# A change to a kernel

A Trainium2 kernel in Tile for eight cores. Each change is traced through the code before it is run; then its result is given, and at the end why.

## The inputs

From the reference program:

~~~python
D_MODEL = 1024
BATCH = 1
SEQ = 256
DEPTH = 2
HEAD_DIM = 64
ROPE_THETA = 10000.0
NORM_EPS = 1e-6
QUERY_BLOCK = 128
A_Q_HEADS = 8
A_KV_HEADS = 2
A_WINDOW = 128
B_HEADS = 8
C_HEADS = 8
C_PATTERNS = ((128, 1), (512, 4), (2048, 16))
D_HEADS = 8
MOBA_BLOCK = 256
MOBA_TOPK = 3
MOBA_Q_CHUNK = 16
PEER_HEADS = 8
PEER_N_KEYS = 128
PEER_N_EXPERTS = PEER_N_KEYS * PEER_N_KEYS
PEER_TOPK = 16
PEER_D_KEY = 256
PEER_TOKEN_CHUNK = 128
N_EVEN = (DEPTH + 1) // 2
N_ODD = DEPTH // 2
AB_IN = (A_Q_HEADS + 2 * A_KV_HEADS + 3 * B_HEADS) * HEAD_DIM
AB_OUT = (A_Q_HEADS + B_HEADS) * HEAD_DIM
CD_IN = 3 * (C_HEADS + D_HEADS) * HEAD_DIM
CD_OUT = (C_HEADS + D_HEADS) * HEAD_DIM
kernel_name = 'hybrid_swa_stick_dilated_moba_peer'
_drawn_inputs = setup_float32
def setup_float32(seed: int = 0) -> dict:
    key = jax.random.key(0)
    ks = jax.random.split(key, 21)
    D = D_MODEL
    def nrm(k, shape, scale):
        return jax.random.normal(k, shape, jnp.float32) * scale
    return {
        'x': nrm(ks[0], (BATCH, SEQ, D), 1.0),
        'c': nrm(ks[1], (BATCH, D), 1.0),
        'ada_w': nrm(ks[2], (DEPTH, D, 6 * D), 0.5 * D ** -0.5),
        'ada_b': nrm(ks[3], (DEPTH, 6 * D), 0.02),
        'norm_mix_g': 1.0 + nrm(ks[4], (DEPTH, D), 0.02),
        'norm_ffn_g': 1.0 + nrm(ks[5], (DEPTH, D), 0.02),
        'w_in_ab': nrm(ks[6], (N_EVEN, D, AB_IN), D ** -0.5),
        'w_out_ab': nrm(ks[7], (N_EVEN, AB_OUT, D), AB_OUT ** -0.5),
        'sinks_a': nrm(ks[8], (N_EVEN, A_Q_HEADS), 1.0),
        'qnorm_a': 1.0 + nrm(ks[9], (N_EVEN, HEAD_DIM), 0.02),
        'knorm_a': 1.0 + nrm(ks[10], (N_EVEN, HEAD_DIM), 0.02),
        'w_in_cd': nrm(ks[11], (N_ODD, D, CD_IN), D ** -0.5),
        'w_out_cd': nrm(ks[12], (N_ODD, CD_OUT, D), CD_OUT ** -0.5),
        'qnorm_c': 1.0 + nrm(ks[13], (N_ODD, HEAD_DIM), 0.02),
        'knorm_c': 1.0 + nrm(ks[14], (N_ODD, HEAD_DIM), 0.02),
        'qnorm_d': 1.0 + nrm(ks[15], (N_ODD, HEAD_DIM), 0.02),
        'knorm_d': 1.0 + nrm(ks[16], (N_ODD, HEAD_DIM), 0.02),
        'peer_wq': nrm(ks[17], (DEPTH, D, PEER_HEADS * PEER_D_KEY), D ** -0.5),
        'peer_subkeys': nrm(ks[18], (DEPTH, 2, PEER_N_KEYS, PEER_D_KEY // 2), (PEER_D_KEY // 2) ** -0.5),
        'peer_u': nrm(ks[19], (DEPTH, PEER_N_EXPERTS, D), D ** -0.5),
        'peer_v': nrm(ks[20], (DEPTH, PEER_N_EXPERTS, D), 1.0),
    }
def setup_float32(seed=0):
    import zlib
    import numpy as np
    out = dict(_drawn_inputs(seed))
    spreads = {}
    factors = {'norm_mix_g': 2.89,
     'sinks_a': 4.446,
     'qnorm_a': 6.495,
     'knorm_a': 5.92,
     'qnorm_c': 8.0,
     'knorm_c': 8.0,
     'qnorm_d': 8.0,
     'knorm_d': 8.0}
    for name, (base, spread) in spreads.items():
        noise = np.random.default_rng([zlib.crc32(name.encode()), seed]).standard_normal(out[name].shape)
        drawn = base * np.exp(spread * noise) if base else spread * noise
        out[name] = jnp.asarray(drawn.astype(out[name].dtype))
    for name, factor in factors.items():
        out[name] = (out[name] * factor).astype(out[name].dtype)
    return out
def setup_inputs():
    return {k: jnp.asarray(v).astype(jnp.bfloat16) for k, v in setup_float32(0).items()}
~~~

## The kernel

This version passes the check below. Parts that the changes do not touch are left out, as marked.

~~~python
import ml_dtypes
import numpy as np
import concourse.bass as bass
from concourse import mybir
F32 = mybir.dt.float32
BF = mybir.dt.bfloat16
I32 = mybir.dt.int32
ACT = mybir.ActivationFunctionType
ALU = mybir.AluOpType
AX = mybir.AxisListType
NPBF = ml_dtypes.bfloat16
GROUPS = [list(range(8))]
NEG = -1.0e9
EPS = 1e-6
# ... lines 15 to 25 left out
def _consts():
# ... lines 27 to 36 left out
    ma = lay(np.where((d >= 0) & (d <= 127), 0.0, NEG), 0.0)
# ... lines 38 to 46 left out
    cb = np.concatenate(
        [np.eye(128), np.ones((128, 128)), ma, mch.astype(np.float64), mcl, md, ms,
# ... lines 49 to 64 left out
def kernel(tc, ins, outs):
# ... lines 66 to 75 left out
    with ExitStack() as es:
        cst = es.enter_context(tc.tile_pool(name="cst", bufs=1))
        wts = es.enter_context(tc.tile_pool(name="wts", bufs=1))
        work = es.enter_context(tc.tile_pool(name="work", bufs=1))
        psp = es.enter_context(tc.tile_pool(name="psp", bufs=1, space=bass.MemoryType.PSUM))
# ... lines 81 to 85 left out
        def ps(dt=F32, n=512):
            return psp.tile([128, n], dt, name="mm", tag="mm", bufs=3)
        def pa(dt=F32, n=512):
            return psp.tile([128, n], dt, name="pa", tag="pa", bufs=3)
        def va():
            return psp.tile([128, 512], F32, name="va", tag="va", bufs=2)
        def wt(shape, dt, name, bufs=1, tag=None):
            return work.tile(shape, dt, name=name, tag=tag or name, bufs=bufs)
        big = []
        def bulk(out, in_):
            ins_ = dma(out=out, in_=in_)
            if len(big) >= 3:
                tc.add_manual_dep(ins_.ins, big[-3].ins.name,
                                  mybir.DependencyInfo(mybir.DependencyClass.Sync, mybir.DependencyReason.DATA),
                                  reason="few bulk loads in flight")
            big.append(ins_)
# ... lines 102 to 110 left out
        cond_i = cst.tile([128, 8], BF, name="cond_i")
        dma(out=cond_i[:], in_=ins["c"].rearrange("o (p k) -> (o p) k", p=128))
        ada = [None, None]
        asrc = [ins["ada_w"][l].rearrange("(p k) n -> p k n", p=128) for l in range(2)]
# ... lines 115 to 117 left out
        def load_ada1(h):
            a = wts.tile([128, 4, 768], BF, name="ada1", tag="ada1", bufs=1)
            for k in range(0, 4, 2):
                bulk(a[:, k : k + 2, :], asrc[1][:, 4 * h + k : 4 * h + k + 2, :])
            return a
        ident_t = cst.tile([128, 128], BF, name="ident")
        dma(out=ident_t[:], in_=ca_d[:])
        ident = ident_t[:]
        prm = cst.tile([48, 128], BF, name="prm")
        for i, nm in enumerate(("norm_mix_g", "norm_ffn_g")):
            dma(out=prm[16 * i : 16 * i + 16, :], in_=ins[nm].rearrange("l (r p) -> (l r) p", p=128))
        dma(out=prm[32:44, :], in_=ins["ada_b"].rearrange("l (b p) -> (l b) p", p=128))
        xn = work.tile([128, 2, 1024], BF, name="xn", tag="oall", bufs=2)
        dma(out=xn[:], in_=ins["x"].rearrange("o (i t) d -> t (o i) d", t=128))
        cf = cst.tile([128, cfn.shape[1]], F32, name="cf")
# ... lines 133 to 137 left out
        sel = cst.tile([128, 8], F32, name="sel")
        dma(out=sel[:], in_=e8_d[bass.ds(pid, 1), :].to_broadcast([128, 8]))
        win = [None, None]
        def load_win(l):
            win[l] = wts.tile([128, 8, 6, 64], BF, name="win", tag="win", bufs=1)
            if l == 0:
                w = ins["w_in_ab"][0]
                offs = [pid * 64, 768 + pid * 64, 512 + (pid // 4) * 64, 1280 + pid * 64,
                        640 + (pid // 4) * 64, 1792 + pid * 64]
            else:
                w = ins["w_in_cd"][0]
# ... lines 149 to 154 left out
        gq = cst.tile([128, 6, 64], BF, name="gq")
        for i, nm in enumerate(("qnorm_a", "knorm_a", "qnorm_c", "knorm_c", "qnorm_d", "knorm_d")):
            dma(out=gq[:, i, :], in_=ins[nm][0:1, :].to_broadcast([128, 64]))
        xo = cst.tile([128, 2, 128], BF, name="xo")
        dma(out=xo[:], in_=ins["x"].rearrange("o (i t) d -> t (o i) d", t=128)[:, :, bass.ds(pid * 128, 128)])
        cb = cst.tile([128, cbn.shape[1] - 256], BF, name="cb")
# ... lines 161 to 165 left out
        m_a, m_ch, m_cl, m_d, m_s, _ = take(386), take(386), take(386), take(386), take(384), take(128)
        iota8 = take(1024).rearrange("p (i t) -> p i t", t=8)
        sink = cst.tile([128, 1], BF, name="sink")
        with nc.allow_non_contiguous_dma(reason="one sink value"):
            dma(out=sink[:], in_=ins["sinks_a"][0:1, bass.ds(pid, 1)].to_broadcast([128, 1]))
        wout = [None, None]
        wq = [None, None]
        sk = cst.tile([128, 4, 128], BF, name="sk")
        def load_wout(l):
            wout[l] = wts.tile([128, 8, 128], BF, name="wout", tag="wout", bufs=1)
            w = ins["w_out_ab" if l == 0 else "w_out_cd"][0]
# ... lines 177 to 179 left out
        def load_wq(l):
            wq[l] = wts.tile([128, 8, 256], BF, name="wq", tag="wq", bufs=1)
            s = ins["peer_wq"][l].rearrange("(k p) n -> p k n", p=128)
            for k in range(0, 8, 4):
                bulk(wq[l][:, k : k + 4], s[:, k : k + 4])
        ci = cst.tile([128, 256], I32, name="ci")
        usrc = [ins["peer_u"][l].rearrange("(i e) d -> e i d", e=128) for l in range(2)]
        vsrc = [ins["peer_v"][l].rearrange("(i e) d -> e i d", e=128) for l in range(2)]
        V = {}
        UT = [None, None]
        def load_u(l):
            UT[l] = wts.tile([128, 16, 8, 128], BF, name="UT", tag="UT", bufs=1)
            for i in range(16):
                bulk(UT[l][:, i].rearrange("p k e -> p (k e)"), usrc[l][:, i, :])
        def load_v(l, h):
# ... lines 195 to 207 stand in the diff
        mean1 = cst.tile([128, 1], F32, name="mean1")
        dve.memset(mean1[:], 1.0 / 1024)
        ones2 = cst.tile([2, 128], F32, name="ones2")
        dve.memset(ones2[:], 1.0)
        cond = cst.tile([128, 8], F32, name="cond")
        dve.tensor_scalar(cond[:], cond_i[:], -80.0, None, ALU.max)
        act.activation(cond[:], cond[:], ACT.Exp, scale=-1.0)
        dve.tensor_scalar_add(cond[:], cond[:], 1.0)
        dve.reciprocal(cond[:], cond[:])
        dve.tensor_mul(cond[:], cond[:], cond_i[:])
        condb = cst.tile([128, 8, 2], BF, name="condb")
        dve.tensor_copy(condb[:, :, 0], cond[:])
        dve.tensor_sub(condb[:, :, 1], cond[:], condb[:, :, 0])
# ... lines 221 to 227 stand in the diff
        def mods_part(p, a, k0):
            for k in range(a.shape[1]):
                for b in range(6):
                    last = pe.matmul(p[:, 2 * b : 2 * b + 2], a[:, k, 128 * b : 128 * b + 128], condb[:, k0 + k, :],
                                     start=(k == 0 and b == 0), stop=(k == a.shape[1] - 1), skip_group_check=True)
            return last
        def mods(l, p, first=None):
            if l == 0:
                pt = ps(BF, 1024)
                pe.transpose(pt[:, 0:44], prm[0:44, :], ident[0:44, 0:44])
                dve.tensor_copy(prmT[:, 0:44], pt[:, 0:44])
            m = cst.tile([128, 6], F32, name=f"mods{l}")
            dve.reduce_sum(m[:], p[:, 0:12].rearrange("p (j a) -> p j a", a=2), axis=AX.X)
            if first is not None:
                dve.tensor_add(m[:], m[:], first[:])
            dve.tensor_add(m[:], m[:], prmT[:, 32 + 6 * l : 38 + 6 * l])
            ma = cst.tile([128, 8, 6], F32, name=f"mall{l}")
            allgather(ma[:], m[:], "R p f -> S p R f", "m")
            mvl = cst.tile([128, 6, 8], F32, name=f"mv{l}")
            dve.tensor_copy(mvl[:], ma[:].rearrange("p r f -> p (r f)").rearrange("p (j r) -> p j r", j=6))
            for i, j in enumerate((1, 4)):
                g = prmT[:, 16 * i + 8 * l : 16 * i + 8 * l + 8]
                dve.scalar_tensor_tensor(mvl[:, j], mvl[:, j], 1.0, g, ALU.add, ALU.mult)
            mv.append(mvl)
        def own_mods(l):
            mvl = mv[l]
            tmp = cst.tile([128, 6, 8], F32, name=f"mt{l}")
            dve.tensor_mul(tmp[:], mvl[:], sel[:].unsqueeze(1).to_broadcast([128, 6, 8]))
            ow = cst.tile([128, 6], F32, name=f"own{l}")
            dve.reduce_sum(ow[:], tmp[:], axis=AX.X)
            own.append(ow)
        p = ps()
        mods_part(p, ada0, 0)
        mods(0, p)
# ... lines 262 to 264 left out
        ssx = cst.tile([128, 2], F32, name="ssx")
        for t in range(2):
            act.activation(xbuf[:, 2048 + 1024 * t : 3072 + 1024 * t], xn[:, t], ACT.Square, scale=1.0 / 32, accum_out=ssx[:, t : t + 1])
            rsqrt(ssx[:, t : t + 1], ssx[:, t : t + 1])
            dve.tensor_scalar_mul(xr2[:, t], xn[:, t], ssx[:, t : t + 1])
        for t in range(2):
            for r4 in range(2):
                p = pa()
                for r in range(4):
                    c0 = (4 * r4 + r) * 128
                    pe.transpose(p[:, 128 * r : 128 * r + 128], xr2[:, t, c0 : c0 + 128], identf)
                (act.copy if r4 % 2 else dve.tensor_copy)(xrT[:, 4 * r4 : 4 * r4 + 4, 128 * t : 128 * t + 128],
                                                          p[:].rearrange("p (r t) -> p r t", r=4))
        xin = []
        for t in range(2):
            xa = wt([128, 8, 264], BF, f"xa{t}")
            h32 = work.tile([128, 8, 128], F32, name="h32", tag="oa", bufs=2)
            xv = xrT[:, :, 128 * t : 128 * t + 128]
            for r in range(8):
                dve.tensor_scalar(h32[:, r], xv[:, r], mv[0][:, 1, r : r + 1], mv[0][:, 0, r : r + 1], ALU.mult, ALU.add)
                if r % 4 == 3:
                    act.copy(xa[:, r - 3 : r + 1, 0:128], h32[:, r - 3 : r + 1])
                    dve.tensor_sub(xa[:, r - 3 : r + 1, 128:256], h32[:, r - 3 : r + 1], xa[:, r - 3 : r + 1, 0:128])
            xin.append(xa)
        vpads = []
        for dt in (F32, BF):
            vp = cst.tile([128, 2, 2, 128], dt, name=f"vpad{len(vpads)}")
            pool.memset(vp[:], 0.0)
# ... lines 293 to 312 stand in the diff
        dma(out=ci[:], in_=ci_d[:, 0:256])
        load_u(0)
        ada1 = load_ada1(0)
# ... lines 316 to 334 stand in the diff
            dve.tensor_copy(s2[:, :, 0], mv[l][:, j])
            dve.tensor_sub(s2[:, :, 1], mv[l][:, j], s2[:, :, 0])
            return s2
        def bias_in(l):
            s2 = shift_parts(l, 0, f"shm{l}")
            p = ps()
            for k in range(8):
                pe.matmul(p[0:2, 0:384], s2[:, k, :], win[l][:, k].rearrange("p j n -> p (j n)"), start=(k == 0), stop=(k == 7))
            r2 = cst.tile([2, 384], F32, name="binr")
            act.copy(r2[:], p[0:2, 0:384])
            p = ps()
            pe.matmul(p[:, 0:384], ones2[:], r2[:], start=True, stop=True)
            b = cst.tile([128, 384], F32, name=f"bin{l}")
            act.copy(b[:], p[:, 0:384])
            return b
        def bias_query(l):
            s2 = shift_parts(l, 3, f"shf{l}")
            p = ps()
            for i in range(2):
                for k in range(8):
                    pe.matmul(p[:, 2 * i : 2 * i + 2], wq[l][:, k, 128 * i : 128 * i + 128], s2[:, k, :],
                              start=(k == 0), stop=(k == 7))
            qb = cst.tile([128, 2], F32, name=f"qb{l}")
            dve.reduce_sum(qb[:], p[:, 0:4].rearrange("p (i a) -> p i a", a=2), axis=AX.X)
            p = ps()
            for i in range(2):
                qbb = wt([128, 128], F32, "qbb", 2)
                dve.tensor_copy(qbb[:], qb[:, i : i + 1].to_broadcast([128, 128]))
                pe.matmul(p[:, 128 * i : 128 * i + 128], qbb[:], skT[:, 2 * l + i], start=True, stop=True)
            b = cst.tile([128, 256], F32, name=f"bq{l}")
            act.copy(b[:], p[:, 0:256])
            return b
        def softmax_scores(l, t, qT, kT, masks):
            n = 128 * (t + 1)
            nk = n + 1 - l
            s = pa()
            pe.matmul(s[:, 0:n], qT, kT[:, 0:n], start=True, stop=False, skip_group_check=True)
            for i, m in enumerate(masks):
                pe.matmul(s[:, 0:nk], ident, m[:, 129 * t : 129 * t + nk], start=False, stop=(i == len(masks) - 1), skip_group_check=True)
            return s
        def softmax_probs(l, t, g, s, dt):
            idn = identf if dt == F32 else ident
            n = 128 * (t + 1)
            nk = n + 1 - l
            nm = wt([128, 1], F32, "nm", 2)
            l_ = wt([128, 1], F32, "l", 2)
            pf = wt([128, 257], F32, "pf", 2)
            pb = wt([128, 256], dt, f"pb{l}", 2, "pb")
            pT = wt([128, 256], dt, f"pT{l}", 2, "pT")
            p = pa(dt, 512)
            dve.tensor_reduce(nm[:], s[:, 0:nk], AX.X, ALU.max, negate=True)
            act.activation(pf[:, 0:nk], s[:, 0:nk], ACT.Exp, bias=nm[:], accum_out=l_[:])
            dve.reciprocal(l_[:], l_[:])
            dve.tensor_scalar_mul(pb[:, 0:n], pf[:, 0:n], l_[:])
            for j in range(t + 1):
                pe.transpose(p[:, 128 * j : 128 * j + 128], pb[:, 128 * j : 128 * j + 128], idn)
            (act.copy if g else dve.tensor_copy)(pT[:, 0:n], p[:, 0:n])
            return pT
        def stick_scores(t, qT, kT):
            z = pa()
            n = 128 * (t + 1)
            for j in range(t + 1):
                pe.matmul(z[:, 128 * j : 128 * j + 128], kT[:, 128 * j : 128 * j + 128], qT, start=(j == 0), stop=False, skip_group_check=True)
            pe.matmul(z[:, 0:n], ident, m_s[:, 128 * t : 128 * t + n], start=False, stop=True, skip_group_check=True)
            return z
        def stick_probs(t, z):
            n = 128 * (t + 1)
            e = wt([128, 256], F32, "ze", 2, "pf")
            act.activation(e[:, 0:n], z[:, 0:n], ACT.Abs)
            zr = wt([128, 256], F32, "zr", 2, "pb")
            dve.tensor_scalar(zr[:, 0:n], z[:, 0:n], 0.0, None, ALU.max)
            act.activation(e[:, 0:n], e[:, 0:n], ACT.Exp, scale=-1.0)
            act.activation(e[:, 0:n], e[:, 0:n], ACT.Ln, bias=onet[:])
            dve.tensor_add(zr[:, 0:n], e[:, 0:n], zr[:, 0:n])
            pe.matmul(z[:, 0:n], tri, zr[:, 0:n], start=False, stop=(t == 0), skip_group_check=True)
            if t:
                pe.matmul(z[:, 0:128], nones, zr[:, 128:256], start=False, stop=True, skip_group_check=True)
            wT = wt([128, 256], F32, "wT", 2, "pT")
            act.activation(wT[:, 0:n], z[:, 0:n], ACT.Exp)
# ... lines 414 to 424 stand in the diff
            for a in range(2):
                nn = 384 if l == 0 or a == 0 else 256
                for k in range(8):
                    last_in[l, t] = pe.matmul(p[:, 0:nn], xa[:, k, 128 * a : 128 * a + 128], w[:, k, 0:nn],
                                              start=(k == 0 and a == 0), stop=(k == 7 and a == 1), skip_group_check=True)
            vdst = vpad[:, t].rearrange("p g n -> p (g n)").rearrange("p (a n) -> p a n", n=64)[:, 0:4:3, :]
            if l == 0:
                pv = p[:, 0:256].rearrange("p (q g n) -> p q g n", q=2, g=2)
                act.mul(qkb[:, 0, 1], pv[:, 0, 1], 0.125)
                act.copy(qkb[:, 1, 1], pv[:, 1, 1])
                xq = pv[:, :, 0:1]
            else:
                xqt = wt([128, 256], F32, "xqt", 2)
                dve.scalar_tensor_tensor(xqt[:], p[:, 0:256], rstd[:], bias[:, 0:256], ALU.mult, ALU.add)
                xq = xqt[:].rearrange("p (q g n) -> p q g n", q=2, g=2)
            sq = wt([128, 2, H, 64], F32, f"xsq{l}", 2, "xsq")
            act.activation(sq[:], xq, ACT.Square, scale=0.125)
            ss = wt([128, 2 * H], F32, f"ss{l}", 2)
            dve.reduce_sum(ss[:], sq[:].rearrange("p q g n -> p (q g) n"), axis=AX.X)
            rsqrt(ss[:], ss[:])
            xs = wt([128, 2, H, 64], F32, f"xs{l}", 2, "xs")
            dve.tensor_mul(xs[:], xq, ss[:].rearrange("p (q g) -> p q g", q=2).unsqueeze(3).to_broadcast([128, 2, H, 64]))
            tb = wt([128, 2, H, 64], F32, f"tb{l}", 2, "tb")
            dve.tensor_mul(tb[:, :, :, 0:32], xs[:, :, :, 32:64], rs[l][:, t, :, :, 0:32])
            dve.tensor_mul(tb[:, :, :, 32:64], xs[:, :, :, 0:32], rs[l][:, t, :, :, 32:64])
            ta = wt([128, 2, H, 64], F32, f"ta{l}", 2, "xsq")
            dve.tensor_mul(ta[:], xs[:], rc[l][:, t])
            dve.tensor_add(qkb[:, :, 0:H], ta[:], tb[:])
            if l == 0:
                act.copy(vdst, p[:, 256:384].rearrange("p (g n) -> p g n", g=2))
# ... lines 455 to 460 stand in the diff
                    pe.transpose(p[0:64, 128 * qk : 128 * qk + 128], qkb[:, qk, g], identf)
                if t == 0:
                    kTs[l, g] = wt([64, 256], F32, f"kT{g}")
                q = wt([64, 128], F32, f"qT{g}", 2)
                (dve.tensor_copy if g == 0 else act.copy)(q[:], p[0:64, 0:128])
                (act.copy if g == 0 else dve.tensor_copy)(kTs[l, g][:, 128 * t : 128 * t + 128], p[0:64, 128:256])
# ... lines 467 to 480 stand in the diff
                    last_pv[l, t] = pe.matmul(p[:, 0:128], vpad[:, j, g], P[:, 128 * j : 128 * j + 128],
                                              start=(g == 0 and j == 0), stop=(g == 1 and j == t), skip_group_check=True)
            n = 2 if l == 0 else 1
            oT = wt([128, n, 128], BF, f"oT{l}{t}")
            act.copy(oT[:, 0], p[:, 0:128])
            if l == 0:
# ... lines 487 to 493 stand in the diff
            for r in range(8):
                for a in range(n):
# ... lines 496 to 502 stand in the diff
            pay = wt([128, 264], BF, f"pay{t}", 2)
            act.activation(pay[:, 0:128], xn_[:], ACT.Copy, scale=gain)
# ... lines 505 to 525 stand in the diff
                for k in range(8):
                    for a in range(2):
                        last_q[l, t] = pe.matmul(p[:, 128 * i : 128 * i + 128], wq[l][:, k, 128 * i : 128 * i + 128],
# ... lines 529 to 534 stand in the diff
            pr_ = ps()
            dg = wt([128, 128], F32, "dg")
            dve.tensor_scalar_mul(dg[:], identf, rstd[:])
            pe.matmul(pr_[:, 0:128], nones, dg[:], start=True, stop=True)
            rbc = wt([128, 128], F32, "rbc", 2)
# ... lines 540 to 548 stand in the diff
            dve.scalar_tensor_tensor(sc[:], psc[:, 0:256], rstd[:], bq[:], ALU.mult, ALU.add)
            dve.scalar_tensor_tensor(sp[:].rearrange("p a n -> p (a n)"), sc[:].bitcast(I32), -128,
                                     ci[:], ALU.bitwise_and, ALU.bitwise_or)
            for a in range(2):
                scr = wt([128, 128], F32, "scr", 2)
                top16(v[:, a], sp[:, a, :].bitcast(F32), scr[:])
            cand = wt([128, 60], F32, "cand", 2)
            comb = wt([128, 60], I32, "comb", 2)
            ki = wt([128, 2, 16], I32, "ki", 2)
            vi = v[:].bitcast(I32)
            def pairs(dst, x1, x2, op):
                o0 = 0
                for a0, na, nb in ((0, 1, 16), (1, 3, 8), (4, 4, 3), (8, 8, 1)):
                    d = dst[:, o0 : o0 + na * nb].rearrange("p (a b) -> p a b", a=na)
                    dve.tensor_tensor(d, x1[:, a0 : a0 + na].unsqueeze(2).to_broadcast([128, na, nb]),
                                      x2[:, 0:nb].unsqueeze(1).to_broadcast([128, na, nb]), op)
                    o0 += na * nb
# ... lines 566 to 568 left out
            act.activation(cm[:], cm[:], ACT.Tanh, scale=0.5)
# ... lines 570 to 576 left out
            dve.tensor_scalar(e1[:], cm[:], -1.0, 1.0, ALU.mult, ALU.add)
            dve.reciprocal(e1[:], e1[:])
            dve.scalar_tensor_tensor(e1[:], cm[:], 1.0, e1[:], ALU.add, ALU.mult)
            dve.scalar_tensor_tensor(e1[:], cand[:], w[:, 15:16], e1[:], ALU.is_ge, ALU.mult)
            key = wt([128, 60], I32, "key", 2)
            dve.scalar_tensor_tensor(key[:], e1[:].bitcast(I32), -16384, comb[:], ALU.bitwise_and, ALU.bitwise_or)
            k16 = wt([128, 16], F32, "k16", 2)
            scr = wt([128, 128], F32, "scr", 2)
            top16(k16[:], key[:].bitcast(F32), scr[:, 0:60])
            R = wt([128, 3, 16], BF, "R", 2)
            kk = k16[:].bitcast(I32)
            gi = wt([128, 16], I32, "gi", 2)
            ab = wt([128, 2, 16], I32, "ab", 2)
            el = wt([128, 1], F32, "el", 2)
            dve.tensor_scalar(gi[:], kk, -16384, None, ALU.bitwise_and)
            dve.reduce_sum(el[:], gi[:].bitcast(F32), axis=AX.X)
            dve.tensor_scalar(ab[:, 0], kk, 7, 127, ALU.logical_shift_right, ALU.bitwise_and)
            dve.tensor_scalar(ab[:, 1], kk, 127, None, ALU.bitwise_and)
# ... lines 595 to 608 stand in the diff
                ob = wt([128, 128, 8], BF, "ob", 2)
                def bc(j):
                    return rt[:, j, t0 : t0 + 8].unsqueeze(1).to_broadcast([128, 128, 8])
                dve.tensor_tensor(oa[:], iota8, bc(0), ALU.is_equal)
                dve.tensor_tensor(ob[:], iota8, bc(1), ALU.is_equal)
                dve.tensor_mul(oa[:], oa[:], bc(2))
                for u0 in range(0, 8, 4):
                    p = ps()
# ... lines 617 to 626 stand in the diff
                for e in range(4):
# ... lines 628 to 636 stand in the diff
            po = wt([128, 1024], BF, "po", 2)
            for h in range(2):
# ... lines 639 to 728 stand in the diff
            dve.tensor_copy(xt[:], p[:, 0:128])
# ... lines 730 to 732 stand in the diff
~~~

## The check

Each version is built for the chip and then run in the instruction-level simulator with its race detector on. The run must end, and the outputs must be finite and agree with the reference within bounds. A version can fail by a data race, a semaphore race, a deadlock, NaN or inf, wrong values, a read of memory that it has not written, or a refusal by the build. The simulator fills memory that was never written with NaN and refuses most reads of bytes that still belong to an earlier tile. Tile gives a tile its slot at its first write; tiles of one tag take their slots in the order in which the code first writes them, while other ready work may be reordered; a deadlock over slots is found when the kernel is built. The race detector takes semaphore waits and drains, with what follows from them, as order. Queue order serves between TensorE's matmuls and transposes, except in the row-tile case below; on another engine it does not order a compute instruction's write after an earlier compute instruction's read, whatever the distance. It also counts as data races, when nothing orders them, two engines on one PSUM bank and 32-partition quadrant, reads included; two matmuls from different row tiles of one tiling mode into one bank and quadrant; and two Pool instructions in which different Q7 cores both read or both write the same 16 partitions, the cores being counted from each operand's start partition. A wait on an engine's compute instruction covers its earlier compute instructions. Most reads of SBUF or PSUM bytes last written under another tensor's name are refused, padding included.

## Change 1, to the kernel above

~~~diff
--- before.py
+++ after.py
@@ -195,13 +195,14 @@
             V[l, h] = wts.tile([128, 8, 1024], BF, name="V", tag="V", bufs=2)
             for j in range(8):
                 bulk(V[l, h][:, j, :], vsrc[l][:, 8 * h + j, :])
-        def transpose_u(l, blocks):
-            for i in blocks:
+        def transpose_u(l):
+            for i in range(16):
                 p = psp.tile([128, 8, 128], BF, name="tu", tag="mm", bufs=3)
                 for k in range(8):
                     pe.transpose(p[:, k, :], UT[l][:, i, k, :], ident)
                 act.copy(UT[l][:, i, 0:3], p[:, 0:3])
                 dve.tensor_copy(UT[l][:, i, 3:8], p[:, 3:8])
+                yield
         act.preload_act_table_set("natural_log_exp_and_others")
         onet = cst.tile([128, 1], F32, name="onet")
         dve.memset(onet[:], 1.0)
@@ -221,7 +222,13 @@
         prmT = cst.tile([128, 48], F32, name="prmT")
         mhalf = cst.tile([128, 4], F32, name="mhalf")
         dve.memset(mhalf[:], -0.5)
-        def rsqrt(o, i):
+        epst = cst.tile([128, 1], F32, name="epst")
+        dve.memset(epst[:], EPS)
+        def rsqrt(o, i, on_act=True):
+            if on_act:
+                act.activation(i, i, ACT.Ln, bias=epst[:])
+                act.activation(o, i, ACT.Exp, scale=-0.5)
+                return
             dve.tensor_scalar_add(i, i, EPS)
             pool.tensor_tensor(o, i, mhalf[:, 0 : o.shape[-1]], ALU.pow)
         mv, own = [], []
@@ -293,20 +300,21 @@
             vpads.append(vp)
         for col in (128, 385):
             dve.tensor_copy(m_a[:, col : col + 1], sink[:])
-        for i in (0, 2, 4):
-            pool.tensor_scalar(gq[:, i, :], gq[:, i, :], 0.125, None, ALU.mult)
         rc, rs = [], []
-        for n0, H in ((0, 1), (1, 2)):
+        def rope(n0, H):
             c_t = cst.tile([128, 2, 2, H, 64], F32, name=f"rc{n0}")
             s_t = cst.tile([128, 2, 2, H, 64], F32, name=f"rs{n0}")
             for g_ in range(H):
                 for qk in range(2):
+                    if qk == 0:
+                        pool.tensor_scalar(gq[:, 2 * (n0 + g_), :], gq[:, 2 * (n0 + g_), :], 0.125, None, ALU.mult)
                     g = gq[:, 2 * (n0 + g_) + qk, :].unsqueeze(1)
                     pool.tensor_mul(c_t[:, :, qk, g_], cosf, g.to_broadcast([128, 2, 64]))
                     pool.tensor_mul(s_t[:, :, qk, g_, 0:32], sinf[:, :, 0:32], g[:, :, 32:64].to_broadcast([128, 2, 32]))
                     pool.tensor_mul(s_t[:, :, qk, g_, 32:64], sinf[:, :, 32:64], g[:, :, 0:32].to_broadcast([128, 2, 32]))
             rc.append(c_t)
             rs.append(s_t)
+        rope(0, 1)
         load_wout(0)
         load_wq(0)
         dma(out=sk[:], in_=ins["peer_subkeys"].rearrange("l i n d -> n (l i) d"))
@@ -316,19 +324,20 @@
         load_v(0, 0)
         load_v(0, 1)
         xown = []
-        p = ps(BF, 1024)
-        for t in range(2):
-            pe.transpose(p[:, 128 * t : 128 * t + 128], xo[:, t, :], ident)
-        for t in range(2):
-            x_ = wt([128, 128], F32, f"xown{t}", 2)
-            dve.tensor_copy(x_[:], p[:, 128 * t : 128 * t + 128])
-            xown.append(x_)
+        def own_x():
+            p = ps(BF, 1024)
+            for t in range(2):
+                pe.transpose(p[:, 128 * t : 128 * t + 128], xo[:, t, :], ident)
+            for t in range(2):
+                x_ = wt([128, 128], F32, f"xown{t}", 2)
+                dve.tensor_copy(x_[:], p[:, 128 * t : 128 * t + 128])
+                xown.append(x_)
         skT = cst.tile([128, 4, 128], F32, name="skT")
-        def rstd_of(xa, t):
+        def rstd_of(xa, t, on_act):
             ss = wt([128, 1], F32, f"ssn{t}", 2)
             dve.reduce_sum(ss[:], xa[:, :, 256:258], axis=AX.XY)
             r = wt([128, 1], F32, f"rstd{t}", 2)
-            rsqrt(r[:], ss[:])
+            rsqrt(r[:], ss[:], on_act)
             return r
         def shift_parts(l, j, name):
             s2 = cst.tile([128, 8, 2], BF, name=name)
@@ -414,11 +423,11 @@
             return wT
         kTs = {}
         last_in, last_pv, last_out, last_hid = {}, {}, {}, {}
-        def mixer(l, t, xa, bias):
+        def mixer(l, t, xa, bias, res):
             H = 1 if l == 0 else 2
             dt = F32 if l == 0 else BF
             vpad = vpads[l]
-            rstd = rstd_of(xa, t) if l else None
+            rstd = rstd_of(xa, t, True) if l else None
             qkb = wt([128, 2, 2, 64], F32, "qkb", 2)
             w = win[l][:].rearrange("p k j n -> p k (j n)")
             p = ps()
@@ -455,6 +464,7 @@
             else:
                 dve.scalar_tensor_tensor(vdst, p[:, 256:384].rearrange("p (g n) -> p g n", g=2), rstd[:],
                                          bias[:, 256:384].rearrange("p (g n) -> p g n", g=2), ALU.mult, ALU.add)
+            yield
             def qkT(g):
                 p = pa()
                 for qk in range(2):
@@ -467,14 +477,21 @@
                 return q[:], kTs[l, g]
             if l == 0:
                 z = stick_scores(t, *qkT(1))
+                yield
                 s1 = softmax_scores(l, t, *qkT(0), [m_a])
+                yield
                 P2 = stick_probs(t, z)
+                yield
                 P1 = softmax_probs(l, t, 0, s1, dt)
             else:
                 s1 = softmax_scores(l, t, *qkT(0), [m_ch, m_cl])
+                yield
                 s2 = softmax_scores(l, t, *qkT(1), [m_d])
+                yield
                 P1 = softmax_probs(l, t, 0, s1, dt)
+                yield
                 P2 = softmax_probs(l, t, 1, s2, dt)
+            yield
             p = ps()
             for g, P in enumerate((P1, P2)):
                 for j in range(t + 1):
@@ -487,7 +504,7 @@
                 dve.tensor_sub(oT[:, 1], p[:, 0:128], oT[:, 0])
             oall = wt([128, 8, n, 128], BF, f"oall{l}", 2, "oall")
             allgather(oall[:], oT[:], "R p a f -> S p R a f", t)
-            return oall
+            res[t] = oall
         def project_out(l, t, oall):
             p = ps()
             n = 2 if l == 0 else 1
@@ -496,7 +513,7 @@
                     last_out[l, t] = pe.matmul(p[:, 0:128], wout[l][:, r, :], oall[:, r, a, :],
                                                start=(r == 0 and a == 0), stop=(r == 7 and a == n - 1))
             return p
-        def residual(p, gate, gain, t):
+        def residual(p, gate, gain, t, res):
             xn_ = wt([128, 128], F32, f"xown{t}", 2)
             dve.scalar_tensor_tensor(xn_[:], p[:, 0:128], gate, xown[t][:], ALU.mult, ALU.add)
             xown[t] = xn_
@@ -505,21 +522,22 @@
             sq = wt([128, 128], F32, f"psq{t}")
             dve.tensor_mul(sq[:], xn_[:], xn_[:])
             dve.scalar_tensor_tensor(pay[:, 128:256], xn_[:], gain, pay[:, 0:128], ALU.mult, ALU.subtract)
+            dve.memset(pay[:, 258:264], 0.0)
+            yield
             q = ps()
             pe.matmul(q[:, 0:1], sq[:], mean1[:], start=True, stop=True)
-            dve.memset(pay[:, 258:264], 0.0)
             dve.tensor_copy(pay[:, 256:257], q[:, 0:1])
             dve.tensor_sub(pay[:, 257:258], q[:, 0:1], pay[:, 256:257])
             xa = wt([128, 8, 264], BF, f"xa{t}")
             allgather(xa[:], pay[:], "R p f -> S p R f", t)
-            return xa
+            res[t] = xa
         def top16(v, src, scratch):
             dve.max(v[:, 0:8], src)
             dve.match_replace(scratch, v[:, 0:8], src, -3.0e38)
             dve.max(v[:, 8:16], scratch)
         last_q = {}
-        def route(l, t, xa, bq):
-            rstd = rstd_of(xa, t)
+        def route(l, t, xa, bq, res):
+            rstd = rstd_of(xa, t, False)
             qT = wt([128, 2, 128], F32, "qryT", 2)
             p = ps()
             for i in range(2):
@@ -529,6 +547,7 @@
                                                  xa[:, k, 128 * a : 128 * a + 128],
                                                  start=(k == 0 and a == 0), stop=(k == 7 and a == 1))
                 (act.copy if i else dve.tensor_copy)(qT[:, i], p[:, 128 * i : 128 * i + 128])
+            yield
             psc = ps()
             for i in range(2):
                 pe.matmul(psc[:, 128 * i : 128 * i + 128], qT[:, i], skT[:, 2 * l + i], start=True, stop=True)
@@ -540,9 +559,11 @@
             act.mul(rbc[:], pr_[:, 0:128], -1.0)
             hn = work.tile([128, 8, 128], F32, name="hn", tag="oa", bufs=2)
             hu = wt([128, 8, 128], BF, "hu", 2)
+            hus[t] = hu
             (pool if t else dve).tensor_mul(hn[:], xa[:, :, 0:128], rbc[:].unsqueeze(1).to_broadcast([128, 8, 128]))
             for r in range(8):
                 act.activation(hu[:, r], hn[:, r], ACT.Identity, bias=mv[l][:, 3, r : r + 1])
+            yield
             sc = wt([128, 256], F32, "sc", 1)
             sp = wt([128, 2, 128], I32, "spk", 1)
             v = wt([128, 2, 16], F32, "v16", 2)
@@ -595,14 +616,16 @@
             dve.reciprocal(el[:], el[:])
             act.copy(R[:, 0:2], ab[:])
             dve.tensor_scalar_mul(R[:, 2], gi[:].bitcast(F32), el[:])
+            yield
             p = ps(BF, 1024)
             pe.transpose(p[0:48, 0:128], R[:].rearrange("p j k -> p (j k)"), ident)
             RT = wt([48, 128], BF, "RT", 2)
             act.copy(RT[:], p[0:48, 0:128])
             rt = wt([128, 3, 16], BF, f"rt{t}", 2)
             alltoall(rt[:], RT[:], "R (j k) (S t) -> S (R k) j t", t, sizes=dict(j=3, k=16, t=16))
-            return rt, hu
-        def gates(l, t, rt):
+            res[t] = rt
+        hus = [None, None]
+        def gates(l, t, rt, res):
             G = wt([128, 128, 16], BF, "G", 2, "oall")
             for t0 in range(0, 16, 8):
                 oa = wt([128, 128, 8], BF, "oa", 2)
@@ -617,10 +640,12 @@
                     for u in range(4):
                         pe.matmul(p[:, 128 * u : 128 * u + 128], ob[:, :, u0 + u], oa[:, :, u0 + u], start=True, stop=True)
                     act.copy(G[:, :, t0 + u0 : t0 + u0 + 4], p[:].rearrange("p (t i) -> p i t", t=4))
+                    if t0 + u0 < 12:
+                        yield
             Gr = wt([128, 8, 16, 16], BF, "Gr", 2)
             alltoall(Gr[:], G[:].rearrange("p (s i) t -> p s i t", s=8), "R p S i t -> S p R i t", t)
-            return Gr
-        def hidden(l, t, hu):
+            res[t] = Gr
+        def hidden(l, t, hu, res):
             act_t = wt([128, 16, 128], BF, "act_t", 2)
             for i in range(0, 16, 4):
                 p = pa()
@@ -628,9 +653,12 @@
                     for k in range(8):
                         last_hid[l, t] = pe.matmul(p[:, 128 * e : 128 * e + 128], UT[l][:, i + e, k, :], hu[:, k, :],
                                                    start=(k == 0), stop=(k == 7))
+                    if e < 3:
+                        yield
                 act.activation(act_t[:, i : i + 4], p[:].rearrange("p (e t) -> p e t", e=4), ACT.Gelu)
-            return act_t
-        def combine(l, t, act_t, Gr):
+                yield
+            res[t] = act_t
+        def combine(l, t, act_t, Gr, res):
             for i in range(0, 16, 4):
                 av = act_t[:, i : i + 4].rearrange("p i (r t) -> p i r t", r=8)
                 dve.tensor_mul(av, av, Gr[:, :, i : i + 4, :].rearrange("p r i t -> p i r t"))
@@ -639,90 +667,155 @@
                 acc = va()
                 for i in range(16):
                     pe.matmul(acc[:], act_t[:, i], V[l, i // 8][:, i % 8, 512 * h : 512 * h + 512], start=(i == 0), stop=(i == 15))
+                    if i % 4 == 3 and i < 15:
+                        yield
                 if h == 0:
                     act.copy(po[:, 0:512], acc[:])
+                    yield
                 else:
                     act.copy(po[:, 512:704], acc[:, 0:192])
                     dve.tensor_copy(po[:, 704:1024], acc[:, 192:512])
             pr = wt([128, 8, 128], BF, "pr", 2, "hu")
             alltoall(pr[:], po[:].rearrange("t (s f) -> t s f", s=8), "R t S f -> S t R f", t)
-            return pr
+            res[t] = pr
         def total(pr):
             p = ps()
             for r in range(8):
                 pe.matmul(p[:, 0:128], pr[:, r, :], ident, start=(r == 0), stop=(r == 7))
             return p
+        def run(g, n=1000):
+            for _ in range(n):
+                if next(g, g) is g:
+                    return False
+            return True
+        def weave(*gs, fill=None, every=1):
+            gs = list(gs)
+            n = 0
+            while gs:
+                for g in list(gs):
+                    if not run(g, 1):
+                        gs.remove(g)
+                    n += 1
+                    if fill is not None and n % every == 0:
+                        run(fill, 1)
         T = range(2)
-        oall = [mixer(0, t, xin[t], None) for t in T]
+        es.enter_context(tc.manual_schedule(engines={mybir.EngineType.PE}))
+        oall, xm, rt, at, Gr, pr, xf = ([None, None] for _ in range(7))
+        m = [mixer(0, t, xin[t], None, oall) for t in T]
+        run(m[0], 1)
+        run(m[1], 1)
+        own_x()
         own_mods(0)
         load_win(1)
-        xm = [None, None]
-        xm[0] = residual(project_out(0, 0, oall[0]), own[0][:, 2:3], own[0][:, 4:5], 0)
-        with tc.issue_after(last_out[0, 0].ins):
-            p = ps(BF, 1024)
-            for i in range(4):
-                pe.transpose(p[:, 128 * i : 128 * i + 128], sk[:, i, :], ident)
-            dve.tensor_copy(skT[:], p[:, 0:512].rearrange("p (i n) -> p i n", i=4))
-            bq = bias_query(0)
-        xm[1] = residual(project_out(0, 1, oall[1]), own[0][:, 2:3], own[0][:, 4:5], 1)
-        with tc.issue_after(last_pv[0, 0].ins):
-            transpose_u(0, range(0, 8))
-        with tc.issue_after(last_pv[0, 1].ins):
-            transpose_u(0, range(8, 16))
+        tu = transpose_u(0)
+        weave(*[run_ for run_ in (m[0], m[1])])
+        rope(1, 2)
+        tc.keep_in_program_order(act.preload_act_table_set("gelu_and_others"))
+        p = ps(BF, 1024)
+        for i in range(4):
+            pe.transpose(p[:, 128 * i : 128 * i + 128], sk[:, i, :], ident)
+        dve.tensor_copy(skT[:], p[:, 0:512].rearrange("p (i n) -> p i n", i=4))
+        run(tu, 4)
+        bq = bias_query(0)
+        o_ = [residual(project_out(0, t, oall[t]), own[0][:, 2:3], own[0][:, 4:5], t, xm) for t in T]
+        run(o_[0], 1)
+        run(tu, 2)
+        run(o_[0])
+        run(tu, 3)
+        run(o_[1], 1)
+        run(tu, 2)
+        run(o_[1])
+        run(tu)
         load_wout(1)
-        rh = [route(0, t, xm[t], bq) for t in T]
-        load_wq(1)
-        with tc.issue_after(last_q[0, 1].ins):
-            p = ps()
-            mods_part(p, ada1, 0)
-            m1 = cst.tile([128, 6], F32, name="mods1a")
-            dve.reduce_sum(m1[:], p[:, 0:12].rearrange("p (j a) -> p j a", a=2), axis=AX.X)
-        ada1 = load_ada1(1)
-        at, Gr = [None, None], [None, None]
-        Gr[0] = gates(0, 0, rh[0][0])
-        at[0] = hidden(0, 0, rh[0][1])
-        with tc.issue_after(last_hid[0, 0].ins):
-            p = ps()
-            mods_part(p, ada1, 4)
-            mods(1, p, m1)
-            own_mods(1)
-        Gr[1] = gates(0, 1, rh[1][0])
-        pr = [None, None]
-        pr[0] = combine(0, 0, at[0], Gr[0])
-        at[1] = hidden(0, 1, rh[1][1])
-        with tc.issue_after(last_hid[0, 1].ins):
-            bi = bias_in(1)
+        def ffn_front(l, side):
+            r = [route(l, t, xm[t], bq, rt) for t in T]
+            run(r[0], 2)
+            run(r[1], 2)
+            h0 = hidden(l, 0, hus[0], at)
+            run(r[0], 1)
+            run(h0, 12)
+            run(r[0])
+            g0 = gates(l, 0, rt[0], Gr)
+            run(r[1], 1)
+            run(h0)
+            side(0)
+            h1 = hidden(l, 1, hus[1], at)
+            run(h1, 4)
+            run(r[1])
+            for _ in range(4):
+                run(g0, 1)
+                run(h1, 2)
+            g1 = gates(l, 1, rt[1], Gr)
+            side(1)
+            for _ in range(4):
+                run(g1, 1)
+                run(h1, 1)
+            run(h1)
+            return [combine(l, 0, at[0], Gr[0], pr), lambda: combine(l, 1, at[1], Gr[1], pr)]
+        m1 = cst.tile([128, 6], F32, name="mods1a")
+        a1 = [ada1, None]
+        def side0(i):
+            p = ps()
+            if i == 0:
+                load_wq(1)
+                mods_part(p, a1[0], 0)
+                dve.reduce_sum(m1[:], p[:, 0:12].rearrange("p (j a) -> p j a", a=2), axis=AX.X)
+                a1[1] = load_ada1(1)
+            else:
+                mods_part(p, a1[1], 4)
+                mods(1, p, m1)
+                own_mods(1)
+        c0, c1 = ffn_front(0, side0)
+        tc.keep_in_program_order(act.preload_act_table_set("natural_log_exp_and_others"))
         load_u(1)
-        xf, oall = [None, None], [None, None]
-        xf[0] = residual(total(pr[0]), own[0][:, 5:6], own[1][:, 1:2], 0)
-        oall[0] = mixer(1, 0, xf[0], bi)
-        pr[1] = combine(0, 1, at[1], Gr[1])
+        bi = bias_in(1)
+        run(c0)
+        c1 = c1()
+        run(c1, 4)
+        f0 = residual(total(pr[0]), own[0][:, 5:6], own[1][:, 1:2], 0, xf)
+        run(f0, 1)
+        run(c1, 2)
+        run(f0)
+        run(c1)
         load_v(1, 0)
         load_v(1, 1)
-        xf[1] = residual(total(pr[1]), own[0][:, 5:6], own[1][:, 1:2], 1)
-        oall[1] = mixer(1, 1, xf[1], bi)
-        with tc.issue_after(last_in[1, 1].ins):
-            bq = bias_query(1)
-        xm = [None, None]
-        for t in T:
-            xm[t] = residual(project_out(1, t, oall[t]), own[1][:, 2:3], own[1][:, 4:5], t)
-        with tc.issue_after(last_pv[1, 0].ins):
-            transpose_u(1, range(0, 8))
-        with tc.issue_after(last_in[1, 1].ins):
-            transpose_u(1, range(8, 16))
-        rh = [route(1, t, xm[t], bq) for t in T]
-        Gr[0] = gates(1, 0, rh[0][0])
-        at[0] = hidden(1, 0, rh[0][1])
-        Gr[1] = gates(1, 1, rh[1][0])
-        pr[0] = combine(1, 0, at[0], Gr[0])
-        at[1] = hidden(1, 1, rh[1][1])
+        tu = transpose_u(1)
+        ma = mixer(1, 0, xf[0], bi, oall)
+        run(ma, 1)
+        f1 = residual(total(pr[1]), own[0][:, 5:6], own[1][:, 1:2], 1, xf)
+        run(f1, 1)
+        run(ma, 1)
+        run(f1)
+        run(ma, 1)
+        run(tu, 2)
+        mb = mixer(1, 1, xf[1], bi, oall)
+        run(ma, 1)
+        run(tu, 1)
+        run(ma, 1)
+        run(mb, 1)
+        run(ma)
+        bq = bias_query(1)
+        weave(mb, fill=tu)
+        tc.keep_in_program_order(act.preload_act_table_set("gelu_and_others"))
+        o0 = residual(project_out(1, 0, oall[0]), own[1][:, 2:3], own[1][:, 4:5], 0, xm)
+        run(o0, 1)
+        run(tu, 1)
+        run(o0)
+        run(tu, 2)
+        o1 = residual(project_out(1, 1, oall[1]), own[1][:, 2:3], own[1][:, 4:5], 1, xm)
+        run(o1, 1)
+        run(tu, 2)
+        run(o1)
+        run(tu)
+        c0, c1 = ffn_front(1, lambda i: None)
+        run(c0)
+        c1 = c1()
         of = out.rearrange("o (i t) d -> t (o i) d", t=128)
-        for t in T:
-            if t:
-                pr[1] = combine(1, 1, at[1], Gr[1])
+        def finish(t):
             p = total(pr[t])
             xl = wt([128, 128], BF, "xl", 2)
             dve.scalar_tensor_tensor(xl[:], p[:, 0:128], own[1][:, 5:6], xown[t][:], ALU.mult, ALU.add)
+            yield
             p = ps(BF, 1024)
             pe.transpose(p[:, 0:128], xl[:], ident)
             xt = wt([128, 128], BF, "xt", 2)
@@ -730,3 +823,10 @@
             fin = wt([128, 8, 128], BF, "fin", 2, "hu")
             allgather(fin[:], xt[:], "R p f -> S p R f", t)
             dma(out=of[:, t, :], in_=fin[:].rearrange("p r f -> p (r f)"))
+        run(c1, 4)
+        e0 = finish(0)
+        run(e0, 1)
+        run(c1, 1)
+        run(e0)
+        run(c1)
+        run(finish(1))
~~~

### Trace

1. Hunks, in order:
   - `transpose_u` becomes a generator over 16 blocks, with `mm` tiles.
   - `rsqrt` gains an ACT path (Ln, then Exp at scale -0.5), with a new `epst` constant.
   - The three 0.125 scalings of `gq` move into `rope`, which is called for (0,1) now and (1,2) later.
   - `own_x` is deferred, and `rstd_of` takes `on_act`.
   - `mixer`, `residual`, `route`, `gates`, `hidden` and `combine` become generators that leave results in `res`.
   - `run` and `weave` are added, and the driver is rewritten under `tc.manual_schedule(engines={PE})`. Every `issue_after` goes. Table preloads are added, and `finish` becomes a generator.

2. `rsqrt` on ACT. `act.activation(i, i, ACT.Ln, bias=epst[:])` computes ln(ss + 1e-6), and `act.activation(o, i, ACT.Exp, scale=-0.5)` gives (ss + eps)^-0.5, the same quantity as before. `epst` is [128, 1] F32 and `dve.memset(epst[:], EPS)` writes it before any call. The Trainium skill on ScalarE states that Exp and Ln share one set, the set preloaded at the start. This closes.

3. `rope`. Is each q gain scaled exactly once? `rope(0, 1)` has g_=0 and scales index 0. `rope(1, 2)` has g_=0,1 and scales indices 2 and 4. Those are the old 0, 2, 4, each scaled before its reads at qk=0. `rc` and `rs` are appended in layer order, and `rope(1, 2)` runs before any layer 1 mixer. This closes.

4. `own_x` and `xown`. The first reader is `residual`, in `o_`, after `own_x()`; `xown` holds two entries by then. The removed returns are replaced: `oall[t]`, `xm[t]`, `rt[t]`, `hus[t]`, `at[t]`, `Gr[t]` and `pr[t]` are read where their generators must have filled them. `oall[t]` is filled in the last leg of `mixer`, so `weave` must finish both mixers first, and it loops until the list is empty.

5. The `weave` of the layer 0 mixers, run by hand. Each mixer yields after the projection (Y1), `stick_scores` (Y2), `softmax_scores` (Y3), `stick_probs` (Y4) and `softmax_probs` (Y5), then does PV and the gather. `run(m[0], 1)` and `run(m[1], 1)` bring both to Y1. The weave then alternates:
   - round 1: z0, then z1
   - round 2: scores s0, then s1
   - round 3: `stick_probs` of m0, then of m1
   - round 4: `softmax_probs` of m0, then of m1
   - round 5: PV of m0, then of m1

6. Tag `pa`, 3 slots. Round 1 leaves z0 and z1 live, and round 2 adds s0. The transposes of m1's `qkT(0)` then need a fourth tile. Can a slot come free while PE stands there? z0 needs a later PE matmul with `tri`. s0, however, is read only by `dve.tensor_reduce(nm[:], s[:, 0:nk], ...)` and by the ACT Exp into `pf`, neither of which needs a later PE instruction. `pf` shares tag `pf`, 2 slots, with `ze`: the order is e0, e1, pf0. e0 is freed by `dve.tensor_add(zr..., e..., zr...)`, again without PE. ACT and DVE are not under the manual schedule, so those later instructions may run first. s0 is released, the transposes proceed, and s1 takes the slot after their copies. This tag closes.

7. Tag `pb`, 2 slots. Round 3 writes zr0 and zr1; round 4 writes pb of m0. zr0 is released by the `tri` matmul of round 3, which precedes round 4 on PE. For t=1 the `nones` matmul also reads zr1, still within round 3. This closes.

8. Tag `pT`, 2 slots. The lines are `wT = wt([128, 256], F32, "wT", 2, "pT")` in `stick_probs` and `pT = wt([128, 256], dt, f"pT{l}", 2, "pT")` in `softmax_probs`. `wt` passes `tag=tag or name, bufs=bufs`, so both names draw from one pair of slots. First writes in code order:
   - wT0 by `act.activation(wT[:, 0:n], z[:, 0:n], ACT.Exp)` in round 3, m0: slot 1
   - wT1 by the same line in round 3, m1: slot 2
   - pT0 by `(act.copy if g else dve.tensor_copy)(pT[:, 0:n], p[:, 0:n])` in round 4, m0: needs a released slot
   - pT1 in round 4, m1: likewise

   Which instruction releases wT0? `stick_probs` ends in `return wT`, which becomes `P2`. Its only reader is the PV matmul in round 5, `pe.matmul(p[:, 0:128], vpad[:, j, g], P[:, 128 * j : 128 * j + 128], ...)`. That loop is `for g, P in enumerate((P1, P2))`, so g=0 reads P1, the pT0 tile, before g=1 reads wT0.

9. Following the cycle:
   - The copy into pT0 waits for the release of wT0 or wT1.
   - wT0's release waits for m0's g=1 PV matmul.
   - With PE held in program order, that matmul stands behind the g=0 matmul with `start=True` into the same PSUM tile, and the g=0 matmul reads pT0.
   - wT1's release waits for m1's PV, which stands later still on PE and itself reads pT1.

   Could reordering on DVE or ACT break the cycle, as for `pa` in step 6? No. The missing release hangs on PE matmuls that consume the very tile being waited for. Even without a PE order, g=1 accumulates into a bank that g=0 must first open. Could pT0 be first-written before wT1? Tiles of one tag are first written in code order, so wT1 comes first.

10. Why the earlier version did not meet this: each `mixer` call ran to its end, so wT and pT of one t used both slots, and the PV of that t freed them before the next t's wT. The weave raises the number of live tiles from two to four, while `bufs` stays 2.

11. The layer 1 mixers, briefly. `ma` is finished by `run(ma)` before `weave(mb, fill=tu)` takes `mb` past Y1, so only one mixer's pair of pT tiles is live there. `hidden` and `gates` interleave one `pa` tile with one `mm` tile, and `combine` holds one `va` tile; these are within their slots. The hazard lies only in the layer 0 weave.

12. Weighing. The arithmetic changes in steps 2 to 4 hold, and `pa` and `pb` have ways out. The `pT` tag needs four live tiles in two slots, and its first releaser depends on the tile that cannot get a slot. That holds on every schedule and comes early in the program. Slot deadlocks are found at build, before any simulated race or value. The forecast is that the build reports a deadlock over the `pT` slots at m0's softmax copy.

Verdict before the run: it deadlocks (chance of passing: 3 in 100).

### Result

The version deadlocked.

~~~text
concourse.bass_interp.DeadlockException: Deadlock detected!
Tile pT0_513 (needed by I-520, InstTensorCopy from kernel.py::400) is waiting for a slot of tag 'pT' of pool 'work' (bufs=2); all of that tag's slots are held by wT_496, wT_507.
Tile wout_858 (needed by I-859, InstDMACopy from kernel.py::96) is waiting for a slot of tag 'wout' (without tag= or offset=, a tile's tag is its name) of pool 'wts' (bufs=1); all of that tag's slots are held by wout_312.
Tile wq_1245 (needed by I-1246, InstDMACopy from kernel.py::96) is waiting for a slot of tag 'wq' (without tag= or offset=, a tile's tag is its name) of pool 'wts' (bufs=1); all of that tag's slots are held by wq_315.
If the tiles on a line above must be live at the same time, raise bufs= for their tag or give some of them another tag.
Core 0, ins I-533, InstTensorCopy from kernel.py::400 deadlocked waiting for instruction I-520, InstTensorCopy from kernel.py::400 to start in instruction I-533
Core 0, ins I-535, InstMatmult from kernel.py::498 deadlocked waiting for instruction I-520, InstTensorCopy from kernel.py::400 to complete in instruction I-535
Core 0, ins I-536, InstMatmult from kernel.py::498 deadlocked waiting for instruction I-535, InstMatmult from kernel.py::498 to start in instruction I-536
Core 0, ins I-538, InstTensorCopy from kernel.py::502 deadlocked waiting for instruction I-536, InstMatmult from kernel.py::498 to complete in instruction I-538
Core 0, ins I-539, InstTensorTensor from kernel.py::504 deadlocked waiting for instruction I-538, InstTensorCopy from kernel.py::502 to complete in instruction I-539
Core 0, ins I-544, InstRemoteDMABroadcastHostgenTriggerAnt from kernel.py::105 deadlocked waiting for instruction I-538, InstTensorCopy from kernel.py::502 to complete in instruction I-544
Core 0, ins I-544, InstRemoteDMABroadcastHostgenTriggerAnt from kernel.py::105 deadlocked waiting for instruction I-539, InstTensorTensor from kernel.py::504 to complete in instruction I-544
[cut]
~~~

## Trying a fix

Step 8 found it: wT_496 and wT_507 are wT0 and wT1, pT0_513 is the layer 0 tile refused at I-520, and I-535 is the waiting PV matmul. A repair can part wT from pT; layer 1's "xqt" pair has the same size and is idle in layer 0.

~~~diff
--- before.py
+++ after.py
@@ -419,5 +419,5 @@
             if t:
                 pe.matmul(z[:, 0:128], nones, zr[:, 128:256], start=False, stop=True, skip_group_check=True)
-            wT = wt([128, 256], F32, "wT", 2, "pT")
+            wT = wt([128, 256], F32, "wT", 2, "xqt")
             act.activation(wT[:, 0:n], z[:, 0:n], ACT.Exp)
             return wT
~~~

wT0 and wT1 take the two xqt slots, pT0 and pT1 the two pT slots, so both layer 0 PV products can issue. Both tags keep two slots of 1 KiB per partition, so space is unchanged. Layer 1's xqt tiles wait only for those finished PV matmuls. The waits on wout_312 and wq_315 should clear as PE advances. The remaining risk is a later slot cycle, a race or a value fault in the rewritten driver; none was found in the printed order. Chance of passing: 80 in 100.

The patched version passed the check.

The run confirms that splitting wT from pT removes the deadlock and that no other fault the check sees lay behind it; the patched version was not run on a chip. The patch cures the fault: the weave and its overlap stay whole, and no tag gains a slot. It ties layer 1's `xqt` tiles to the release of layer 0's wT tiles. By the code, a third `pT` slot in both lines would also break the cycle, if 1 KiB more per partition fits; that was not run.

## Why change 1 failed

The deciding rule, from the message and the code: a slot is freed only after its tile's last access, read or write, and tiles of one tag are first written in code order. So a tag deadlocks when every held tile's last access depends on the tile that still waits. The version before the change ran each `mixer` to its end, so the PV products of one t freed both slots before the next t's wT.

On a chip. The build stops while the instructions are being ordered, so no program exists and nothing reaches a chip.

The trace in hindsight. Steps 8 and 9 decided it.

Step 12, "the `pT` tag needs four live tiles", is false; step 10's "from two to four" holds only as a count in code order, not of slots required. Three suffice by the code: m1's copy can wait for m0's PV, which of this tag reads only pT0 and wT0 and so needs no fourth slot. The patched version gives the four tiles two slots in each of two tags.

The other recounts hold: five yields, the rounds, the `pb` slots. The message lists no `pa` or `pb` tile as waiting, which agrees with steps 6 and 7. The failing build stopped before steps 2 to 4 and 11 could be tested; the patched version leaves those lines as they were and passes, which agrees with them. No second fault showed.

To carry over. When generators that ran whole are interleaved, list each tag's first writes in the new code order and ask whether the last access, read or write, of every tile that holds a slot needs, by data or by queue order, the tile still waiting.
